# A change to a kernel

A Trainium2 kernel in raw Bass. Each change is traced through the code before it is run; then its result is given, and at the end why.

## The inputs

From the reference program:

~~~python
D_MODEL = 1024
BATCH = 1
SEQ = 512
DEPTH = 1
GRID_W = 64
MEM_LEN = 256
HEAD_DIM = 64
N_Q_HEADS = D_MODEL // HEAD_DIM
N_KV_HEADS = 4
GQA_GROUP = N_Q_HEADS // N_KV_HEADS
Q_WIDTH = N_Q_HEADS * HEAD_DIM
KV_WIDTH = N_KV_HEADS * HEAD_DIM
N_FOURIER_GROUPS = 4
FOURIER_GROUP_DIM = 128
FOURIER_WIDTH = N_FOURIER_GROUPS * FOURIER_GROUP_DIM
IN_WIDTH = Q_WIDTH + 2 * KV_WIDTH + FOURIER_WIDTH + 2 * D_MODEL
ROPE_AXIS_DIM = HEAD_DIM // 2
ROPE_THETA = 10000.0
Q_BLOCK = 128
N_CROSS_HEADS = 4
CROSS_HEAD_DIM = 64
CROSS_WIDTH = N_CROSS_HEADS * CROSS_HEAD_DIM
D_FF = 2816
RMS_EPS = 1e-6
kernel_name = "hybrid_fnet_axial_gqa_macaron_encoder"
_drawn_inputs = setup_inputs
def setup_inputs(seed: int = 0) -> dict:
    key = jax.random.key(seed)
    ks = iter(jax.random.split(key, 32))
    f32 = jnp.float32
    def dense(shape):
        return jax.random.normal(next(ks), (DEPTH,) + shape, f32) * (shape[0] ** -0.5)
    def gain(shape):
        return 1.0 + 0.1 * jax.random.normal(next(ks), shape, f32)
    return {
        "x": jax.random.normal(next(ks), (BATCH, SEQ, D_MODEL), f32),
        "mem": jax.random.normal(next(ks), (BATCH, MEM_LEN, D_MODEL), f32),
        "g_ffn1": gain((DEPTH, D_MODEL)),
        "w1_gate": dense((D_MODEL, D_FF)),
        "w1_up": dense((D_MODEL, D_FF)),
        "w1_down": dense((D_FF, D_MODEL)),
        "g_mix": gain((DEPTH, D_MODEL)),
        "w_in": dense((D_MODEL, IN_WIDTH)),
        "q_gain": gain((DEPTH, HEAD_DIM)),
        "k_gain": gain((DEPTH, HEAD_DIM)),
        "w_fourier_branch": dense((FOURIER_WIDTH, D_MODEL)),
        "w_attn_branch": dense((Q_WIDTH, D_MODEL)),
        "w_out": dense((D_MODEL, D_MODEL)),
        "g_cross": gain((DEPTH, D_MODEL)),
        "g_mem": gain((DEPTH, D_MODEL)),
        "w_cq": dense((D_MODEL, CROSS_WIDTH)),
        "w_ck": dense((D_MODEL, CROSS_WIDTH)),
        "w_cv": dense((D_MODEL, CROSS_WIDTH)),
        "w_co": dense((CROSS_WIDTH, D_MODEL)),
        "g_ffn2": gain((DEPTH, D_MODEL)),
        "w2_gate": dense((D_MODEL, D_FF)),
        "w2_up": dense((D_MODEL, D_FF)),
        "w2_down": dense((D_FF, D_MODEL)),
        "g_final": gain((D_MODEL,)),
    }
def setup_inputs(seed=0):
    import zlib
    import numpy as np
    out = dict(_drawn_inputs(seed))
    spreads = {}
    factors = {'q_gain': 8.0, 'k_gain': 8.0, 'g_cross': 5.5, 'g_mem': 3.931, 'g_ffn2': 5.153}
    for name, (base, spread) in spreads.items():
        noise = np.random.default_rng([zlib.crc32(name.encode()), seed]).standard_normal(out[name].shape)
        drawn = base * np.exp(spread * noise) if base else spread * noise
        out[name] = __import__('jax').numpy.asarray(drawn.astype(out[name].dtype))
    for name, factor in factors.items():
        out[name] = (out[name] * factor).astype(out[name].dtype)
    return out
~~~

## The kernel

This version passes the check below. Parts that the changes do not touch are left out, as marked.

~~~python
from contextlib import ExitStack
import numpy as np
import concourse.bass as bass
from concourse import mybir
ACT = mybir.ActivationFunctionType
ALU = mybir.AluOpType
AX = mybir.AxisListType
F32 = mybir.dt.float32
F32R = mybir.dt.float32r
P = 128
TOKENS = 512
D_MODEL = 1024
D_TILES = D_MODEL // P
MEM_LEN = 256
HEAD_DIM = 64
N_HEADS = 16
N_KV = 4
N_CROSS = 4
# ... lines 19 to 21 left out
PAIRS = D_TILES // 2
GROUPS = 4
EPS = 1e-6
SCALE = HEAD_DIM ** -0.5
COLS = 2 * P
CHUNK = D_TILES * COLS
# ... lines 28 to 35 left out
C_OUT = C_BRANCH + 4 * PAIRS
C_CK = C_OUT + PAIRS
C_CQ, C_CV, C_CO = C_CK + 1, C_CK + 2, C_CK + 3
# ... lines 39 to 42 left out
def encoder_block(nc, xT, memT, stream, gains, head_gains, rope, channel_dft, identity, outT):
    with ExitStack() as ctx:
# ... lines 45 to 55 left out
        row_factor = at("row_factor", [P, TOKENS], 64)
        square_sum = at("square_sum", [P, TOKENS], 66)
        SM = 68
# ... lines 59 to 65 left out
        ch_hi = at("ch_hi", [P, 2 * P], SM + 4, F32R)
        ch_lo = at("ch_lo", [P, 2 * P], SM + 5, F32R)
        row_max = at("row_max", [P, 2, 4], SM + 6)
        T = SM + 6.25
        newton = at("newton", [P, TOKENS], T + 2)
        neg_half = at("neg_half", [P, TOKENS], T + 4)
# ... lines 72 to 76 left out
        V = T + 12
# ... lines 78 to 84 left out
        f_lo = at("f_lo", [P, GROUPS, TOKENS], V + 56, F32R)
        f_hi = at("f_hi", [P, GROUPS, TOKENS], V + 64, F32R)
        v_tok = at("v_tok", [P, 4, N_KV * HEAD_DIM], V + 88)
# ... lines 88 to 92 left out
        hneg_half = at("hneg_half", [P, 2, TOKENS], V + 112)
# ... lines 94 to 110 left out
        a_hi = at("a_hi", [P, GROUPS, TOKENS], V + 72, F32R)
        a_lo = at("a_lo", [P, GROUPS, TOKENS], V + 80, F32R)
# ... lines 113 to 118 left out
        q1 = [at(f"q1_{b}", [P, TOKENS], q_at[b], F32R) for b in range(4)]
# ... lines 120 to 129 left out
        cross_q = at("cross_q", [P, 2, TOKENS], V + 32)
# ... lines 131 to 141 left out
        ps_a, ps_b, ps_c, ps_d = (psum(f"ps_{c}") for c in "abcd")
        stat = ps_d[:, 1, :]
# ... lines 144 to 155 left out
        chunk_used = sem("chunk_used")
        FREE = 1
        def sems(tag, *steps):
            return {step: sem(f"{tag}_{step}") for step in steps}
# ... lines 160 to 172 left out
        norms = {"ffn1": Norm(0, 0, 0), "mix": Norm(1, 0, 0), "cross": Norm(2, 1, 1), "ffn2": Norm(3, 2, 2),
# ... lines 174 to 176 left out
        pr = sems("proj", "out", "v_turned", "v_tok", "y_full", "y_hi", "f_hi", "f_lo", "a_full",
                  "a_hi", "a_lo")
        hd = sems("head", "sq", "sq_hi", "sq_lo", "stat", "neg_half", "root", "y_sq", "t_mul", "factor",
# ... lines 180 to 183 left out
        cr = sems("cr", "k_out", "q_out", "v_out", "co_hi", "co_lo", "co_tile")
# ... lines 185 to 190 left out
        def convert_hi(act, b, q, cols=CHUNK, first=False):
            act.wait_ge(raw_loaded[b], 16 * q + 16)
            if not first:
                act.wait_ge(chunk_used, 2 * q + b - 1)
            nc.scalar.activation(w_hi[b][:, 0:cols], raw[b][:, 0:cols], ACT.Copy).then_inc(w_hi_made, 1)
        def convert_lo(dve, b, q, cols=CHUNK):
            dve.wait_ge(w_hi_made, 2 * q + b + 1)
            nc.vector.tensor_tensor(w_lo[b][:, 0:cols], raw[b][:, 0:cols],
                                    w_hi[b][:, 0:cols].bitcast(F32), ALU.subtract).then_inc(w_lo_made, 1)
        def product(out, w, x, start, stop):
            nc.tensor.matmul(out, w[0], x[0], start=start, stop=False)
            nc.tensor.matmul(out, w[0], x[1], start=False, stop=False)
            return nc.tensor.matmul(out, w[1], x[0], start=False, stop=stop)
        def weight(b, k, m, cols=COLS):
            s = slice(k * cols + m * P, k * cols + (m + 1) * P)
            return w_hi[b][:, s], w_lo[b][:, s]
        def part(pair, k, cols=slice(None)):
# ... lines 208 to 221 stand in the diff
                return self.buffers[i // self.per_kv % len(self.buffers)]
            def half(self, i):
                return slice(HEAD_DIM * (i % 2), HEAD_DIM * (i % 2) + HEAD_DIM)
        main = Attention("main", N_HEADS, TOKENS, kq[:, 2:10, :], kq[:, 2:10, :], kq[:, 0:2, :], v_tok[:, :, :],
                         kv_main, N_HEADS // N_KV, p_main)
        cross = Attention("crossatt", N_CROSS, MEM_LEN, cross_q[:, :, :], cross_o[:, :, :], cross_k[:, :, :],
# ... lines 228 to 235 stand in the diff
            def load(b, q, cols=CHUNK, first=False):
                if not first:
                    sp.wait_ge(w_lo_made, 2 * q + b - 1)
                sp.dma_start(raw[b][:, 0:cols], stream[2 * q + b, :, 0:cols]).then_inc(raw_loaded[b], 16)
            def ffn_stream(c0):
# ... lines 241 to 249 left out
            half = CHUNK // 2
            for p in range(PAIRS):
                sp.dma_start(h[:, 2 * p:2 * p + 2, :], xT[:, 2 * p:2 * p + 2, :]).then_inc(x_loaded[p], 16)
                if p == 0:
                    sp.dma_start(raw[0][:, 0:half], stream[0, :, 0:half]).then_inc(first_half["loaded"], 16)
# ... lines 255 to 275 left out
        def _(pool):
# ... lines 277 to 298 left out
            def minus(out, a, hi):
                return nc.gpsimd.tensor_tensor(out, a, hi.bitcast(F32), ALU.subtract)
            def low_parts(at_):
                for i in range(at_.heads):
# ... lines 303 to 307 left out
                    if at_ is main and i % 4 == 1 and i // 4 + 1 < N_KV:
                        g = i // 4 + 1
                        k1, k2, v1, v2 = at_.buffers[g % 2]
# ... lines 311 to 333 left out
        def _(act):
            def copy(out, in_, scale=1.0):
                return nc.scalar.activation(out, in_, ACT.Copy, scale=scale)
# ... lines 337 to 385 left out
            for d in range(D_TILES):
# ... lines 387 to 389 left out
                if d == 4:
                    act.wait_ge(raw_loaded[0], 16)
                    copy(w_hi[0][:, CHUNK // 2:], raw[0][:, CHUNK // 2:]).then_inc(w_hi_made, 1)
# ... lines 393 to 398 left out
            act.wait_ge(chunk_used, C_IN)
            act.dma_start(rope_cos[:, :], rope[0]).then_inc(rope_loaded, 16)
            act.dma_start(rope_sin[:, :], rope[1]).then_inc(rope_loaded, 16)
            root(norms["mix"])
            def square_heads(s):
                act.wait_ge(pr["out"], s + 1 if s == 0 else s + 2)
                if s >= 1:
                    act.wait_ge(hd["stat"], s)
                nc.scalar.activation(hsq[:, :, :], kq[:, 2 * s:2 * s + 2, :], ACT.Square).then_inc(hd["sq"], 1)
# ... lines 408 to 413 stand in the diff
                inverse_root(hrsq[:, :, :], hneg_half[:, :, :]).then_inc(hd["root"], 1)
                act.wait_ge(hd["root"], s + 1)
                nc.scalar.activation(hnewton[:, :, :], hrsq[:, :, :], ACT.Square).then_inc(hd["y_sq"], 1)
            q0 = C_IN // 2
            act.wait_ge(consts_loaded, 48)
            copy(ch_hi[:, :], ch_raw[:, :]).then_inc(ch_hi_made, 1)
            convert_hi(act, 0, q0 + 1)
            square_heads(0)
            convert_hi(act, 1, q0 + 1)
# ... lines 423 to 428 stand in the diff
            copy(f_hi[:, 0:2, :], f_t[:, 0:2, :]).then_inc(pr["f_hi"], 1)
            head_root(4)
            act.wait_ge(pr["out"], 8)
            copy(f_hi[:, 2:4, :], f_t[:, 2:4, :]).then_inc(pr["f_hi"], 1)
            def k_high(at_, g):
                k1, k2, v1, v2 = at_.buffers[g % len(at_.buffers)]
                source = at_.k_tiles[at_.half(g), g // 2, :]
                if g >= len(at_.buffers):
                    act.wait_ge(at_.s["pv"], at_.per_kv * (g - 1))
                copy(k1[LOW, :], source).then_inc(at_.s["k_hi"], 1)
                copy(k1[HIGH, :], source).then_inc(at_.s["k_hi"], 1)
                copy(k2[LOW, :], source).then_inc(at_.s["k_hi"], 1)
            def v_high(at_, g):
                k1, k2, v1, v2 = at_.buffers[g % len(at_.buffers)]
                values = at_.v_rows[:, :, HEAD_DIM * g:HEAD_DIM * (g + 1)]
                copy(v1[:, :, LOW], values).then_inc(at_.s["v_hi"], 1)
                copy(v1[:, :, 2 * HEAD_DIM:], values).then_inc(at_.s["v_hi"], 1)
            def q_high(at_, i):
                source = at_.q_tiles[at_.half(i), i // 2, :]
# ... lines 448 to 454 stand in the diff
            def exponentials(at_, i):
                for j in range(at_.pairs):
                    act.wait_ge(at_.s["st_full"], at_.pairs * i + j + 1)
                    if i >= 1:
                        act.wait_ge(at_.s["p_lo"], at_.pairs * (i - 1) + j + 1)
                    two = slice(2 * j, 2 * j + 2)
                    nc.scalar.activation(at_.p_raw[:, two, :], st_pair(at_, i, j)[:, :, :], ACT.Exp, scale=SCALE)\
                        .then_inc(at_.s["p"], 1)
                if at_.pairs == 2:
# ... lines 464 to 466 left out
                    copy(p_hi[i % 2][:, 2:4, :], at_.p_raw[:, 2:4, :]).then_inc(at_.s["p_hi1"], 1)
            def invert(at_, i):
                e = at_.half(i)
                act.wait_ge(at_.s["pv"], i + 1)
                nc.scalar.activation(denom[e, :], pv_bank[at_.half(i + 1), :], ACT.Ln).then_inc(at_.s["log_denom"], 1)
                act.wait_ge(at_.s["log_denom"], i + 1)
                nc.scalar.activation(denom[e, :], denom[e, :], ACT.Exp, scale=-1.0).then_inc(at_.s["inv_denom"], 1)
            def attention(at_, before_last):
                for i in range(at_.heads):
                    if i >= 2:
                        invert(at_, i - 2)
                    exponentials(at_, i)
                    if i + 1 < at_.heads:
                        shift_in(at_, i + 1)
                    if i + 3 < at_.heads:
                        q_high(at_, i + 3)
                    if at_ is main and i % 4 == 1 and i // 4 + 1 < N_KV:
                        k_high(at_, i // 4 + 1)
                        v_high(at_, i // 4 + 1)
                    if at_ is main and i == 1:
                        convert_hi(act, 1, C_BRANCH // 2)
                invert(at_, at_.heads - 2)
                before_last()
                invert(at_, at_.heads - 1)
            act.preload_act_table_set("natural_log_exp_and_others")
            for tt in range(4):
                act.wait_ge(pr["y_full"], tt + 1)
                copy(y_hi[:, tt, :], y_pipes[tt].rearrange("p a b -> p (a b)")).then_inc(pr["y_hi"], 1)
            convert_hi(act, 1, q0 + 4)
            act.wait_ge(hd["roped"], 5)
            k_high(main, 0)
            for i in range(3):
                q_high(main, i)
            act.wait_ge(pr["v_tok"], 1)
            v_high(main, 0)
            convert_hi(act, 0, C_BRANCH // 2, BRANCH_K[0] * COLS)
# ... lines 503 to 509 stand in the diff
                    copy(x_hi[:, k, :], h[:, k, :], gain[:, 1, k:k + 1]).then_inc(br["x_hi"], 1)
            attention(main, lambda: split_x(range(4)))
            split_x(range(4, D_TILES))
            act.preload_act_table(ACT.Sigmoid)
            act.wait_ge(main.s["o"], N_HEADS)
            for half in range(2):
                s = slice(4 * half, 4 * half + 4)
                copy(o_hi[:, s, :], main.out_tiles[:, s, :]).then_inc(br["o_hi"], 1)
            def branch(m, last):
                q = C_BRANCH // 2 + 2 * m
                convert_hi(act, 0, q + 1)
                act.wait_ge(br["gf_out"], m + 1 + FREE)
                nc.scalar.activation(gf_t[:, :, :], gf_t[:, :, :], ACT.Sigmoid).then_inc(br["sig_f"], 1)
                convert_hi(act, 1, q + 1)
                act.wait_ge(br["ga_out"], m + 1 + FREE)
# ... lines 525 to 539 left out
            for p in range(PAIRS):
# ... lines 541 to 545 left out
                if p == 0:
                    act.wait_ge(mm["neg_half"], 1)
                    inverse_root(mrsq[:, :], mneg_half[:, :]).then_inc(mm["root"], 1)
                else:
                    act.wait_ge(mm["normed"], 1)
                    for k in range(*((0, 4), (4, 8), (8, 8))[p - 1]):
                        copy(mem_hi[:, k, :], mem[:, k, :], gain[:, 5, k:k + 1]).then_inc(mm["hi"], 1)
            root(n)
            act.preload_act_table_set("natural_log_exp_and_others")
            convert_hi(act, 0, C_CK // 2 + 1)
# ... lines 556 to 574 stand in the diff
                for m in range(2):
                    refresh(n, 3, 2 * p + m, m, n.at(f"h_new{m}", p + 1))
            convert_hi(act, 1, C_CK // 2 + 2)
            ffn("ffn2", "final", C_FFN2, 4, True)
            root(norms["final"])
        @block.vector
        def _(dve):
            def tt(out, a, b, op):
                return nc.vector.tensor_tensor(out, a, b, op)
            def minus(out, a, hi):
                return tt(out, a, hi.bitcast(F32), ALU.subtract)
            def clear(n):
                nc.vector.memset(square_sum[:, :], 0.0).then_inc(n["summed"], 1)
            def low(n, gain_row, d):
                dve.wait_ge(*n.at("x_hi", d + 1))
                nc.vector.scalar_tensor_tensor(x_lo[:, d, :], h[:, d, :], gain[:, gain_row, bass.ds(d, 1)],
                                               x_hi[:, d, :].bitcast(F32), ALU.mult, ALU.subtract)\
                    .then_inc(n["x_lo"], 1)
# ... lines 593 to 600 left out
            def residual(n, d, m, bank, factor):
                nc.vector.scalar_tensor_tensor(h[:, d, :], bank, factor, h[:, d, :], ALU.mult, ALU.add)\
                    .then_inc(n[f"h_new{m}"], 1)
            def half_mean(out, sums, count):
                return nc.vector.tensor_scalar(out, sums, -0.5 / count, -0.5 * EPS, ALU.mult, ALU.add)
# ... lines 606 to 619 left out
            rf = wide(row_factor[:, :])
# ... lines 621 to 661 left out
            half = CHUNK // 2
            for d in range(D_TILES):
# ... lines 664 to 666 left out
                if d == 4:
                    dve.wait_ge(w_hi_made, 1)
                    minus(w_lo[0][:, half:], raw[0][:, half:], w_hi[0][:, half:]).then_inc(w_lo_made, 1)
# ... lines 670 to 677 left out
            factor(norms["mix"])
            def project_out(u, b, out):
                dve.wait_ge(chunk_used, C_IN + u + 1)
                tt(out, pipes[b][:, :, :], rf, ALU.mult).then_inc(pr["out"], 1)
            def square_low(s):
                dve.wait_ge(hd["sq_hi"], s + 1)
                minus(hsq_lo[:, :, :], hsq[:, :, :], hsq_hi[:, :, :]).then_inc(hd["sq_lo"], 1)
            def f_low(half):
                s = slice(2 * half, 2 * half + 2)
# ... lines 687 to 698 stand in the diff
                    f_low(1)
                dve.wait_ge(hd["t_mul"], s + 1)
                nc.vector.scalar_tensor_tensor(hrsq[:, :, :], hnewton[:, :, :], 1.5, hrsq[:, :, :],
                                               ALU.add, ALU.mult).then_inc(hd["factor"], 1)
                dve.wait_ge(hd["factor"], s + 1)
                if s >= 1:
                    dve.wait_ge(hd["mul"], 2 * s)
                nc.vector.scalar_tensor_tensor(normed[:, :, :], kq[:, 2 * s:2 * s + 2, :], head_gain[:, s:s + 1],
                                               hrsq[:, :, :], ALU.mult, ALU.mult).then_inc(hd["scaled"], 1)
                if s >= 1:
                    dve.wait_ge(hd["roped"], s)
                dve.wait_ge(hd["scaled"], s + 1)
                nc.vector.stream_shuffle(shuffled[:, :, :], normed[:, :, :], [(i + 16) % 32 for i in range(32)])\
                    .then_inc(hd["shuffled"], 1)
            project_out(0, 0, kq[:, 0:2, :])
            convert_lo(dve, 0, q0 + 1)
            square_low(0)
            dve.wait_ge(ch_hi_made, 1)
            minus(ch_lo[:, :], ch_raw[:, :], ch_hi[:, :]).then_inc(ch_lo_made, 1)
            project_out(1, 1, v_t[:, :, :])
            convert_lo(dve, 1, q0 + 1)
            for u in range(2, 6):
# ... lines 721 to 730 stand in the diff
            norm_heads(4)
            def k_low(at_, g):
                k1, k2, v1, v2 = at_.buffers[g % len(at_.buffers)]
                e = at_.half(g)
                dve.wait_ge(at_.s["k_hi"], 3 * (g + 1))
                minus(k1[HIGH, :], at_.k_tiles[e, g // 2, :], k1[e, :]).then_inc(at_.s["k_all"], 1)
            def v_low(at_, g):
                k1, k2, v1, v2 = at_.buffers[g % len(at_.buffers)]
                dve.wait_ge(at_.s["v_hi"], 2 * (g + 1))
# ... lines 740 to 755 stand in the diff
                                               row_max[:, i % 2, :].unsqueeze(2).to_broadcast([P, 4, P]),
                                               ALU.mult, ALU.mult).then_inc(at_.s["diag"], 1)
            def probabilities(at_, i):
                if i >= 2:
                    dve.wait_ge(at_.s["pv"], i - 1)
                dve.wait_ge(at_.s["p"], at_.pairs * i + 1)
                nc.vector.tensor_copy(p_hi[i % 2][:, 0:2, :], at_.p_raw[:, 0:2, :]).then_inc(at_.s["p_hi0"], 1)
            def normalize(at_, i):
                e = at_.half(i)
                dve.wait_ge(at_.s["inv_denom"], i + 1)
                tt(at_.out_tiles[e, i // 2, :], pv_bank[e, :], denom[e, :], ALU.mult).then_inc(at_.s["o"], 1)
            def attention(at_, before_last):
                for i in range(at_.heads):
                    later = i + 2 < at_.heads
                    if i >= 2:
                        normalize(at_, i - 2)
                    probabilities(at_, i)
# ... lines 773 to 782 stand in the diff
                before_last()
                normalize(at_, at_.heads - 1)
            for tt_ in range(4):
                dve.wait_ge(pr["y_hi"], tt_ + 1)
                minus(y_lo[:, tt_, :], y_pipes[tt_].rearrange("p a b -> p (a b)"), y_hi[:, tt_, :])\
# ... lines 788 to 799 stand in the diff
            v_low(main, 0)
            convert_lo(dve, 0, C_BRANCH // 2, BRANCH_K[0] * COLS)
# ... lines 802 to 808 stand in the diff
                    nc.vector.scalar_tensor_tensor(x_lo[:, k, :], h[:, k, :], gain[:, 1, k:k + 1],
                                                   x_hi[:, k, :].bitcast(F32), ALU.mult, ALU.subtract)\
                        .then_inc(br["x_lo"], 1)
            attention(main, lambda: split_x(range(4)))
            split_x(range(4, D_TILES))
            for half in range(2):
                s = slice(4 * half, 4 * half + 4)
                dve.wait_ge(br["o_hi"], half + 1)
                minus(o_lo[:, s, :], main.out_tiles[:, s, :], o_hi[:, s, :]).then_inc(br["o_lo"], 1)
            def branch(m, last):
                q = C_BRANCH // 2 + 2 * m
                convert_lo(dve, 0, q + 1)
                dve.wait_ge(chunk_used, 2 * q + 2)
                tt(gf_t[:, :, :], ps_b[:, :, :], rf, ALU.mult).then_inc(br["gf_out"], 1)
                convert_lo(dve, 1, q + 1)
                dve.wait_ge(br["sig_f"], m + 1)
                tt(gf_t[:, :, :], ps_a[:, :, :], gf_t[:, :, :], ALU.mult).then_inc(br["yf"], 1)
                dve.wait_ge(chunk_used, 2 * q + 3)
# ... lines 827 to 849 left out
            for p in range(PAIRS):
# ... lines 851 to 859 left out
                if p == 0:
                    dve.wait_ge(mm["stat"], 1)
                    half_mean(mneg_half[:, :], ps_a[:, 0, 0:MEM_LEN], D_MODEL).then_inc(mm["neg_half"], 1)
                    dve.wait_ge(mm["neg_half"], 1)
                    refine(mrsq[:, :], mrsq[:, :], mneg_half[:, :], mnewton[:, :], mm["root"], mm["newton"],
                           mm["factor"])
                    tt(mem[:, :, :], mem[:, :, :], wide(mrsq[:, :], D_TILES), ALU.mult).then_inc(mm["normed"], 1)
                else:
                    for k in range(*((0, 4), (4, 8), (8, 8))[p - 1]):
                        dve.wait_ge(mm["hi"], k + 1)
                        nc.vector.scalar_tensor_tensor(mem_lo[:, k, :], mem[:, k, :], gain[:, 5, k:k + 1],
                                                       mem_hi[:, k, :].bitcast(F32), ALU.mult, ALU.subtract)\
                            .then_inc(mm["lo"], 1)
            factor(n)
            dve.wait_ge(chunk_used, C_CK + 1)
            nc.vector.tensor_copy(cross_k[:, :, :], ps_a[:, :, 0:MEM_LEN]).then_inc(cr["k_out"], 1)
            convert_lo(dve, 0, C_CK // 2 + 1)
# ... lines 877 to 908 stand in the diff
            factor(n)
            for d in range(D_TILES):
                nc.vector.scalar_tensor_tensor(final_t[:, d, :], h[:, d, :], gain[:, 4, d:d + 1],
                                               row_factor[:, :], ALU.mult, ALU.mult).then_inc(out_ready, 1)
        @block.tensor
        def _(pe):
            def sum_rows(n):
                pe.wait_ge(*n.at("summed", D_TILES + 1))
                nc.tensor.matmul(stat, ones[:, :], square_sum[:, :], start=True, stop=True).then_inc(n["stat"], 1)
            def project(b, out, chunk):
                pe.wait_ge(w_lo_made, chunk + 1)
                for m in range(2):
# ... lines 921 to 927 stand in the diff
                    if halves and k == D_TILES // 2:
# ... lines 929 to 939 stand in the diff
                    project(0, ps_a, c0 + 2 * j)
                    pe.wait_ge(f["up_out"], j)
                    project(1, ps_b, c0 + 2 * j + 1)
                down0 = c0 + 2 * FF_PAIRS
                with pe.Fori(0, PAIRS) as p:
                    for i in range(4):
# ... lines 946 to 956 left out
                        last.then_inc(chunk_used, 1)
            for reader in (norm_sems["h_new0"], norm_sems["h_new1"], hd["neg_half"], br["yf"], br["ya"], br["gf_out"],
                           br["ga_out"]):
                pe.sem_inc(reader, FREE)
            pe.wait_ge(consts_set, 6)
            ffn("ffn1", "mix", C_FFN1)
            def head_sums(s):
                pe.wait_ge(hd["sq_lo"], s + 1)
                pe.wait_ge(hd["neg_half"], s + FREE)
                for m in range(2):
                    nc.tensor.matmul(ps_c[:, m, :], head_ones[:, :], hsq_hi[:, m, :], start=True, stop=False)
# ... lines 968 to 974 stand in the diff
            pe.wait_ge(consts_loaded, 48)
            pe.wait_ge(pr["out"], 2)
            for kt in range(4):
                for m in range(2):
                    last = nc.tensor.transpose(ps_d[:, kt // 2, (kt % 2) * COLS + m * P:(kt % 2) * COLS + (m + 1) * P],
                                               v_t[:, m, kt * P:(kt + 1) * P], ident[:, :])
            last.then_inc(pr["v_turned"], 1)
            head_sums(0)
            with pe.Fori(0, 2) as t:
                for b in (1, 0):
                    s = 2 * t + 2 - b
                    pe.wait_ge(pr["out"], s + 1)
                    project(b, pipes[b], C_IN + 2 + s)
                    head_sums(s)
            pe.wait_ge(pr["out"], 6)
            project(1, ps_b, C_IN + 7)
            def scores(at_, i, j):
# ... lines 992 to 1003 stand in the diff
                if i >= 1:
                    pe.wait_ge(at_.s["shift_in"], i)
                nc.tensor.matmul(shift_bank, pick[:, :], diag[:, :, :], start=True, stop=True)\
                    .then_inc(at_.s["shift"], 1)
            def turned_scores(at_, i):
                k1, k2, v1, v2 = at_.kv(i)
                pe.wait_ge(at_.s["shift_in"], i + 1)
                pe.wait_ge(at_.s["q_lo"], i + 1)
                for j in range(at_.pairs):
                    if at_ is main and i == 0:
                        pe.wait_ge(pr["a_lo"], j + 1)
                    if at_.pairs * i + j >= 2:
                        pe.wait_ge(at_.s["p"], at_.pairs * i + j - 1)
                    for t in range(2):
                        s = slice((2 * j + t) * P, (2 * j + t + 1) * P)
                        bank = st_pair(at_, i, j)[:, t, :]
                        nc.tensor.matmul(bank, k1[:, s], q1[i % 4][:, :], start=True, stop=False)
                        last = nc.tensor.matmul(bank, k2[:, s], q2[i % 4][:, :], start=False, stop=True)
                    last.then_inc(at_.s["st_full"], 1)
            def values(at_, i, j):
                k1, k2, v1, v2 = at_.kv(i)
                e = slice(HEAD_DIM * (i % 2), HEAD_DIM * (i % 2) + P)
                if j == 0:
                    pe.wait_ge(at_.s["v_all"], 2 * (i // at_.per_kv) + 2)
                    if i >= 1:
                        pe.wait_ge(at_.s["o"], i)
                pe.wait_ge(at_.s["p_lo"], at_.pairs * i + j + 1)
                for kt in (2 * j, 2 * j + 1):
                    last = product(pv_bank, (v1[:, kt, e], v2[:, kt, e]), part((p_hi[i % 2], p_lo[i % 2]), kt),
                                   kt == 0, kt == 2 * at_.pairs - 1)
                if j == at_.pairs - 1:
                    last.then_inc(at_.s["pv"], 1)
            def attention(at_, before_last):
                pe.wait_ge(at_.s["consts"], 4 * len(at_.buffers))
                for i in range(at_.heads):
                    turned_scores(at_, i)
# ... lines 1040 to 1046 stand in the diff
                before_last()
# ... lines 1048 to 1061 stand in the diff
                       (1, 0): lambda: scores(main, 1, 0),
                       (1, 1): lambda: scores(main, 1, 1)}
            for i in range(2):
                pe.wait_ge(w_lo_made, C_DFT + i + 1)
# ... lines 1066 to 1074 stand in the diff
                        last.then_inc(chunk_used, 1)
                    if i == 1 and g % 2 == 1:
                        last.then_inc(pr["a_full"], 1)
                    if (i, g) in between:
                        between[i, g]()
            pe.drain().then_inc(chunk_used, 1)
            def first_fourier_branch():
                pe.wait_ge(main.s["row_max"], 2 * N_HEADS)
                fourier_branch(C_BRANCH)
            def fourier_branch(c):
# ... lines 1085 to 1088 left out
                last.then_inc(chunk_used, 1)
# ... lines 1090 to 1117 left out
            def out_pair(p, b):
# ... lines 1119 to 1130 left out
                last.then_inc(chunk_used, 1)
            out_pair(0, 0)
            pe.wait_ge(mm["sum"], 1)
            pe.wait_ge(br["yf"], PAIRS + FREE)
            nc.tensor.matmul(ps_a[:, 0, 0:MEM_LEN], ones[:, :], msum[:, :], start=True, stop=True)\
                .then_inc(mm["stat"], 1)
            for p in range(1, PAIRS):
                out_pair(p, p % 2)
            pe.wait_ge(mm["lo"], D_TILES)
            pe.wait_ge(w_lo_made, C_CK + 1)
            pe.wait_ge(mm["factor"], 1)
            for m in range(2):
                for k in range(D_TILES):
# ... lines 1144 to 1152 stand in the diff
                for k in range(D_TILES):
                    s = slice(k * COLS, (k + 1) * COLS)
                    last = product(ps_c[:, mt, 0:COLS], part((mem_hi, mem_lo), k, slice(mt * P, (mt + 1) * P)),
                                   (w_hi[0][:, s], w_lo[0][:, s]), k == 0, k == D_TILES - 1)
                return last
# ... lines 1158 to 1169 stand in the diff
                pe.wait_ge(cr["co_lo"], k + 1)
                for d in tiles:
                    last = product(co_banks[d], weight(1, k, d, D_MODEL), part((co_hi, co_lo), k), k == 0, k == 1)
                    if k == 1:
# ... lines 1174 to 1180 stand in the diff
            pe.wait_ge(cross.s["p"], N_CROSS)
            co(0, range(4, 6))
            pe.wait_ge(cross.s["o"], N_CROSS)
            co(0, range(6, D_TILES))
            co(1, range(D_TILES))
            pe.drain().then_inc(chunk_used, 1)
# ... lines 1187 to 1228 left out
def kernel(**inputs):
# ... lines 1230 to 1233 left out
    heads = np.stack([a["k_gain"][0]] + [a["q_gain"][0]] * 7, axis=1)
# ... lines 1235 to 1254 left out
~~~

## The check

Each version is built for the chip and then run in the instruction-level simulator with its race detector on. The run must end, and the outputs must be finite and agree with the reference within bounds. A version can fail by a data race, a semaphore race, a deadlock, NaN or inf, wrong values, a read of memory that it has not written, or a refusal by the build. The simulator fills memory that was never written with NaN and refuses most reads of bytes that still belong to an earlier tile.

## Change 1, to the kernel above

~~~diff
--- before.py
+++ after.py
@@ -208,14 +208,16 @@
             return pair[0][:, k, cols], pair[1][:, k, cols]
         x_parts = (x_hi, x_lo)
         pipes = (ps_a, ps_b)
-        y_pipes = (ps_b, ps_c, ps_a, ps_d)
+        y_pipes = (ps_c, ps_d, ps_a, ps_b)
+        dft_pipes = (ps_c, ps_b)
         co_banks = [ps[:, m, :] for ps in (ps_a, ps_b, ps_c, ps_d) for m in range(2)]
         class Attention:
             def __init__(self, tag, heads, keys, q_tiles, out_tiles, k_tiles, v_rows, buffers, per_kv, p_raw):
                 self.heads, self.keys, self.pairs = heads, keys, keys // (2 * P)
+                self.steps = 2 * keys // TOKENS
                 self.q_tiles, self.out_tiles, self.k_tiles, self.v_rows = q_tiles, out_tiles, k_tiles, v_rows
                 self.buffers, self.per_kv, self.p_raw = buffers, per_kv, p_raw
-                self.s = sems(tag, "consts", "k_hi", "k_all", "v_hi", "v_all", "q_hi", "q_lo", "s_full",
+                self.s = sems(tag, "consts", "k_hi", "k_all", "v_hi", "v_all", "q_hi", "q_hi2", "q_lo", "s_full",
                               "row_max", "diag", "shift", "shift_in", "st_full", "p", "p_hi0", "p_hi1", "p_lo", "pv",
                               "log_denom", "inv_denom", "o")
             def kv(self, i):
@@ -228,8 +230,11 @@
                           cross_v[:, :, :], kv_cross, 1, p_cross)
         LOW, HIGH = slice(0, HEAD_DIM), slice(HEAD_DIM, P)
         pv_bank, shift_bank = ps_d[:, 0, :], ps_d[:, 1, :]
+        def score_tiles(at_, j):
+            n = 2 * TOKENS // at_.keys
+            return range(n * j, n * j + n), ps_a.rearrange("p a (c k) -> p (a c) k", k=at_.keys)
         def st_pair(at_, i, j):
-            return (ps_b, ps_c)[j if at_.pairs == 2 else i % 2]
+            return dft_pipes[j if at_.pairs == 2 else 1 - i % 2]
         block = ctx.enter_context(nc.Block())
         @block.sync
         def _(sp):
@@ -408,6 +413,11 @@
                 act.wait_ge(hd["sq"], s + 1)
                 copy(hsq_hi[:, :, :], hsq[:, :, :]).then_inc(hd["sq_hi"], 1)
             def head_root(s):
+                act.wait_ge(hd["stat"], s + 1)
+                if s >= 1:
+                    act.wait_ge(hd["t_mul"], s)
+                nc.scalar.activation(hneg_half[:, :, :], ps_c[:, :, :], ACT.Copy, bias=-0.5 * EPS,
+                                     scale=-0.5 / HEAD_DIM).then_inc(hd["neg_half"], 1)
                 act.wait_ge(hd["neg_half"], s + 1 + FREE)
                 if s >= 1:
                     act.wait_ge(hd["scaled"], s)
@@ -423,6 +433,10 @@
             for u in range(2, 6):
                 convert_hi(act, u % 2, q0 + u // 2 + 1)
                 square_heads(u - 1)
+                if u == 2:
+                    act.wait_ge(pr["v_turned"], 1)
+                    copy(v_tok[:, :, :].rearrange("p a b -> p (a b)"),
+                         ps_d[:, :, :].rearrange("p a b -> p (a b)")).then_inc(pr["v_tok"], 1)
                 head_root(u - 2)
             convert_hi(act, 0, q0 + 4)
             act.wait_ge(pr["out"], 7)
@@ -448,7 +462,6 @@
                 if i >= 4:
                     act.wait_ge(at_.s["st_full"], at_.pairs * (i - 3))
                 copy(q1[i % 4][LOW, :], source).then_inc(at_.s["q_hi"], 1)
-                copy(q1[i % 4][HIGH, :], source).then_inc(at_.s["q_hi"], 1)
             def shift_in(at_, i):
                 act.wait_ge(at_.s["shift"], i + 1)
                 copy(q2[i % 4][HIGH, :], shift_bank[HIGH, :]).then_inc(at_.s["shift_in"], 1)
@@ -503,7 +516,7 @@
             shift_in(main, 0)
             for half in range(2):
                 act.wait_ge(pr["a_full"], half + 1)
-                copy(a_hi[:, 2 * half:2 * half + 2, :], y_pipes[half][:, :, :]).then_inc(pr["a_hi"], 1)
+                copy(a_hi[:, 2 * half:2 * half + 2, :], dft_pipes[half][:, :, :]).then_inc(pr["a_hi"], 1)
             def split_x(tiles):
                 act.wait_ge(main.s["pv"], N_HEADS - (tiles[0] == 0))
                 for k in tiles:
@@ -556,19 +569,21 @@
             act.wait_ge(cr["k_out"], 1)
             for g in range(N_CROSS):
                 k_high(cross, g)
-            act.wait_ge(cr["q_out"], 1)
             for i in range(3):
+                act.wait_ge(cr["q_out"], i // 2 + 1)
                 q_high(cross, i)
+            convert_hi(act, 1, C_CK // 2 + 1)
             shift_in(cross, 0)
             act.wait_ge(cr["v_out"], 1)
             for g in range(N_CROSS):
                 v_high(cross, g)
-            convert_hi(act, 1, C_CK // 2 + 1)
-            convert_hi(act, 0, C_CK // 2 + 2)
             def co_high(k):
                 act.wait_ge(cross.s["o"], 2 * k + 2)
                 copy(co_hi[:, k, :], cross_o[:, k, :]).then_inc(cr["co_hi"], 1)
-            attention(cross, lambda: co_high(0))
+            def before_last():
+                co_high(0)
+                convert_hi(act, 0, C_CK // 2 + 2)
+            attention(cross, before_last)
             co_high(1)
             n = norms["ffn2"]
             for p in range(PAIRS):
@@ -687,12 +702,10 @@
                 dve.wait_ge(pr["f_hi"], half + 1)
                 minus(f_lo[:, s, :], f_t[:, s, :], f_hi[:, s, :]).then_inc(pr["f_lo"], 1)
             def norm_heads(s):
-                dve.wait_ge(hd["stat"], s + 1)
-                half_mean(hneg_half[:, :, :], ps_c[:, :, :], HEAD_DIM).then_inc(hd["neg_half"], 1)
-                dve.wait_ge(hd["neg_half"], s + 1 + FREE)
                 if s == 4:
                     f_low(0)
                     project_out(7, 1, f_t[:, 2:4, :])
+                dve.wait_ge(hd["neg_half"], s + 1 + FREE)
                 dve.wait_ge(hd["y_sq"], s + 1)
                 tt(hnewton[:, :, :], hnewton[:, :, :], hneg_half[:, :, :], ALU.mult).then_inc(hd["t_mul"], 1)
                 if s == 4:
@@ -721,10 +734,6 @@
                 project_out(u, u % 2, kq[:, 2 * u - 2:2 * u, :])
                 convert_lo(dve, u % 2, q0 + u // 2 + 1)
                 square_low(u - 1)
-                if u == 2:
-                    dve.wait_ge(pr["v_turned"], 1)
-                    nc.vector.tensor_copy(v_tok[:, :, :].rearrange("p a b -> p (a b)"),
-                                          ps_d[:, :, :].rearrange("p a b -> p (a b)")).then_inc(pr["v_tok"], 1)
                 norm_heads(u - 2)
             project_out(6, 0, f_t[:, 0:2, :])
             convert_lo(dve, 0, q0 + 4)
@@ -740,16 +749,23 @@
                 values = at_.v_rows[:, :, HEAD_DIM * g:HEAD_DIM * (g + 1)]
                 minus(v2[:, :, LOW], values, v1[:, :, LOW]).then_inc(at_.s["v_all"], 1)
                 minus(v2[:, :, 2 * HEAD_DIM:], values, v1[:, :, LOW]).then_inc(at_.s["v_all"], 1)
+            def q_high(at_, i):
+                if i >= 4:
+                    dve.wait_ge(at_.s["st_full"], at_.pairs * (i - 3))
+                nc.vector.tensor_copy(q1[i % 4][HIGH, :], at_.q_tiles[at_.half(i), i // 2, :])\
+                    .then_inc(at_.s["q_hi2"], 1)
             def q_low(at_, i):
+                dve.wait_ge(at_.s["q_hi"], i + 1)
+                dve.wait_ge(at_.s["q_hi2"], i + 1)
                 e = at_.half(i)
-                dve.wait_ge(at_.s["q_hi"], 2 * (i + 1))
                 minus(q2[i % 4][LOW, :], at_.q_tiles[e, i // 2, :], q1[i % 4][e, :]).then_inc(at_.s["q_lo"], 1)
             def row_maxima(at_, i, j):
-                dve.wait_ge(at_.s["s_full"], 2 * i + j + 1)
-                nc.vector.tensor_reduce(row_max[:, i % 2, 2 * j:2 * j + 2], ps_a[:, :, 0:at_.keys], AX.X, ALU.max)\
+                tiles, bank = score_tiles(at_, j)
+                dve.wait_ge(at_.s["s_full"], at_.steps * i + j + 1)
+                nc.vector.tensor_reduce(row_max[:, i % 2, tiles[0]:tiles[-1] + 1], bank, AX.X, ALU.max)\
                     .then_inc(at_.s["row_max"], 1)
             def diagonal(at_, i):
-                dve.wait_ge(at_.s["row_max"], 2 * i + 2)
+                dve.wait_ge(at_.s["row_max"], at_.steps * (i + 1))
                 if i >= 1:
                     dve.wait_ge(at_.s["shift"], i)
                 nc.vector.scalar_tensor_tensor(diag[:, :, :], wide(ident[:, :], 4), -1.0,
@@ -773,10 +789,13 @@
                     if later:
                         row_maxima(at_, i + 2, 0)
                     if i + 3 < at_.heads:
+                        q_high(at_, i + 3)
+                    if later:
+                        if at_.steps == 2:
+                            row_maxima(at_, i + 2, 1)
+                        diagonal(at_, i + 2)
+                    if i + 3 < at_.heads:
                         q_low(at_, i + 3)
-                    if later:
-                        row_maxima(at_, i + 2, 1)
-                        diagonal(at_, i + 2)
                     if at_ is main and i == 1:
                         convert_lo(dve, 1, C_BRANCH // 2)
                 normalize(at_, at_.heads - 2)
@@ -788,12 +807,15 @@
                     .then_inc(pr["out"], 1)
             convert_lo(dve, 1, q0 + 4)
             k_low(main, 0)
+            q_high(main, 0)
             q_low(main, 0)
             row_maxima(main, 0, 0)
             row_maxima(main, 0, 1)
             diagonal(main, 0)
+            q_high(main, 1)
             q_low(main, 1)
             row_maxima(main, 1, 0)
+            q_high(main, 2)
             q_low(main, 2)
             row_maxima(main, 1, 1)
             diagonal(main, 1)
@@ -802,7 +824,7 @@
             for half in range(2):
                 dve.wait_ge(pr["a_hi"], half + 1)
                 s = slice(2 * half, 2 * half + 2)
-                minus(a_lo[:, s, :], y_pipes[half][:, :, :], a_hi[:, s, :]).then_inc(pr["a_lo"], 1)
+                minus(a_lo[:, s, :], dft_pipes[half][:, :, :], a_hi[:, s, :]).then_inc(pr["a_lo"], 1)
             def split_x(tiles):
                 for k in tiles:
                     dve.wait_ge(br["x_hi"], k + 1)
@@ -877,32 +899,39 @@
             for g in range(N_CROSS):
                 k_low(cross, g)
             dve.wait_ge(chunk_used, C_CQ + 1)
-            tt(cross_q[:, :, :], ps_b[:, :, :], rf, ALU.mult).then_inc(cr["q_out"], 1)
-            for i in range(3):
-                q_low(cross, i)
+            for t in range(2):
+                tt(cross_q[:, t, :], ps_b[:, t, :], row_factor[:, :], ALU.mult).then_inc(cr["q_out"], 1)
+                dve.wait_ge(cr["q_out"], t + 1)
+                q_high(cross, 2 * t)
             row_maxima(cross, 0, 0)
-            row_maxima(cross, 0, 1)
             diagonal(cross, 0)
+            q_high(cross, 1)
+            q_low(cross, 0)
+            q_low(cross, 1)
+            convert_lo(dve, 1, C_CK // 2 + 1)
             row_maxima(cross, 1, 0)
-            row_maxima(cross, 1, 1)
             diagonal(cross, 1)
+            q_low(cross, 2)
             dve.wait_ge(chunk_used, C_CV + 1)
             nc.vector.tensor_copy(cross_v[:, :, :], ps_c[:, :, 0:MEM_LEN]).then_inc(cr["v_out"], 1)
             for g in range(N_CROSS):
                 v_low(cross, g)
-            convert_lo(dve, 1, C_CK // 2 + 1)
-            convert_lo(dve, 0, C_CK // 2 + 2)
             def co_low(k):
                 dve.wait_ge(cr["co_hi"], k + 1)
                 minus(co_lo[:, k, :], cross_o[:, k, :], co_hi[:, k, :]).then_inc(cr["co_lo"], 1)
-            attention(cross, lambda: co_low(0))
+            def before_last():
+                co_low(0)
+                convert_lo(dve, 0, C_CK // 2 + 2)
+            attention(cross, before_last)
             co_low(1)
             n = norms["ffn2"]
             clear(n)
-            for d in range(D_TILES):
-                dve.wait_ge(cr["co_tile"], d + 1)
-                residual(n, d, d % 2, co_banks[d], 1.0)
-                low(n, 3, d)
+            for d in range(D_TILES + 1):
+                if d < D_TILES:
+                    dve.wait_ge(cr["co_tile"], d + 1)
+                    residual(n, d, d % 2, co_banks[d], 1.0)
+                if d > 0:
+                    low(n, 3, d - 1)
             convert_lo(dve, 1, C_CK // 2 + 2)
             ffn("ffn2", "final", C_FFN2, 4, True)
             n = norms["final"]
@@ -921,7 +950,7 @@
                     for k in range(D_TILES):
                         last = product(out[:, m, :], weight(b, k, m), part(x_parts, k), k == 0, k == D_TILES - 1)
                 last.then_inc(chunk_used, 1)
-            def project_new(b, out, chunk, n, halves=False):
+            def project_new(b, out, chunk, n, halves=False, sums_after=D_TILES):
                 pe.wait_ge(*((first_half["lo"], 1) if halves else (w_lo_made, chunk + 1)))
                 for k in range(D_TILES):
                     pe.wait_ge(*n.at("x_lo", k + 1))
@@ -929,11 +958,13 @@
                         pe.wait_ge(w_lo_made, chunk + 1)
                     for m in range(2):
                         last = product(out[:, m, :], weight(b, k, m), part(x_parts, k), k == 0, k == D_TILES - 1)
-                last.then_inc(chunk_used, 1)
+                    if k == D_TILES - 1:
+                        last.then_inc(chunk_used, 1)
+                    if k == sums_after - 1:
+                        sum_rows(n)
             def ffn(tag, nxt, c0):
                 f, n = ffns[tag], norms[nxt]
                 project_new(0, ps_a, c0, norms[tag], halves=c0 == 0)
-                sum_rows(norms[tag])
                 project(1, ps_b, c0 + 1)
                 with pe.Fori(1, FF_PAIRS) as j:
                     pe.wait_ge(f["gate_out"], j)
@@ -968,7 +999,6 @@
                     last = nc.tensor.matmul(ps_c[:, m, :], head_ones[:, :], hsq_lo[:, m, :], start=False, stop=True)
                 last.then_inc(hd["stat"], 1)
             project_new(0, ps_a, C_IN, norms["mix"])
-            sum_rows(norms["mix"])
             project(1, ps_b, C_IN + 1)
             pe.wait_ge(pr["out"], 1)
             project(0, ps_a, C_IN + 2)
@@ -992,12 +1022,14 @@
                 k1, k2, v1, v2 = at_.kv(i)
                 if j == 0:
                     pe.wait_ge(at_.s["k_all"], i // at_.per_kv + 1)
-                    pe.wait_ge(at_.s["q_hi"], 2 * (i + 1))
-                if 2 * i + j >= 1:
-                    pe.wait_ge(at_.s["row_max"], 2 * i + j)
-                for t in range(2):
-                    s = slice((2 * j + t) * P, (2 * j + t + 1) * P)
-                    last = nc.tensor.matmul(ps_a[:, t, 0:at_.keys], q1[i % 4][:, s], k1[:, :], start=True, stop=True)
+                    pe.wait_ge(at_.s["q_hi"], i + 1)
+                    pe.wait_ge(at_.s["q_hi2"], i + 1)
+                if at_.steps * i + j >= 1:
+                    pe.wait_ge(at_.s["row_max"], at_.steps * i + j)
+                tiles, bank = score_tiles(at_, j)
+                for t, qt in enumerate(tiles):
+                    last = nc.tensor.matmul(bank[:, t, :], q1[i % 4][:, qt * P:(qt + 1) * P], k1[:, :],
+                                            start=True, stop=True)
                 last.then_inc(at_.s["s_full"], 1)
             def shift(at_, i):
                 pe.wait_ge(at_.s["diag"], i + 1)
@@ -1040,7 +1072,7 @@
                     if i + 1 < at_.heads:
                         shift(at_, i + 1)
                     for j in range(2):
-                        if i + 2 < at_.heads:
+                        if i + 2 < at_.heads and j < at_.steps:
                             scores(at_, i + 2, j)
                         if i >= 1 and j < at_.pairs:
                             values(at_, i - 1, j)
@@ -1048,14 +1080,18 @@
                 for j in range(at_.pairs):
                     values(at_, at_.heads - 1, j)
             pe.wait_ge(ch_lo_made, 1)
-            pe.wait_ge(pr["f_lo"], 2)
             pe.wait_ge(hd["neg_half"], 5 + FREE)
-            for tt_ in range(4):
-                for g in range(GROUPS):
-                    last = product(y_pipes[tt_][:, g // 2, (g % 2) * COLS:(g % 2 + 1) * COLS],
-                                   part((f_hi, f_lo), g, slice(tt_ * P, (tt_ + 1) * P)), (ch_hi[:, :], ch_lo[:, :]),
-                                   True, True)
-                last.then_inc(pr["y_full"], 1)
+            for g0 in (0, 2):
+                pe.wait_ge(pr["f_lo"], g0 // 2 + 1)
+                for tt_ in range(4):
+                    if y_pipes[tt_] is ps_b:
+                        pe.wait_ge(pr["out"], 8)
+                    for g in (g0, g0 + 1):
+                        last = product(y_pipes[tt_][:, g // 2, (g % 2) * COLS:(g % 2 + 1) * COLS],
+                                       part((f_hi, f_lo), g, slice(tt_ * P, (tt_ + 1) * P)), (ch_hi[:, :], ch_lo[:, :]),
+                                       True, True)
+                    if g0 == 2:
+                        last.then_inc(pr["y_full"], 1)
             between = {(0, 1): lambda: scores(main, 0, 0),
                        (0, 2): lambda: scores(main, 0, 1),
                        (0, 3): lambda: shift(main, 0),
@@ -1066,9 +1102,9 @@
                 for g in range(GROUPS):
                     for tt_ in range(4):
                         if i == 0:
-                            pe.wait_ge(pr["out"], 9 + tt_ if g % 2 == 0 or g // 2 == 0 else 12)
+                            pe.wait_ge(pr["out"], 9 + tt_ if g < 2 else 12)
                         s = slice(tt_ * TOKENS, (tt_ + 1) * TOKENS)
-                        last = product(y_pipes[g // 2][:, g % 2, :],
+                        last = product(dft_pipes[g // 2][:, g % 2, :],
                                        part((y_hi, y_lo), tt_, slice(g * COLS + i * P, g * COLS + (i + 1) * P)),
                                        (w_hi[i][:, s], w_lo[i][:, s]), i == 0 and tt_ == 0, i == 1 and tt_ == 3)
                     if g == GROUPS - 1 and i == 0:
@@ -1144,9 +1180,8 @@
                     last = product(ps_a[:, m, 0:MEM_LEN], weight(0, k, m), part((mem_hi, mem_lo), k),
                                    k == 0, k == D_TILES - 1)
             last.then_inc(chunk_used, 1)
-            sum_rows(n)
             pe.wait_ge(br["gf_out"], PAIRS + FREE)
-            project_new(1, ps_b, C_CQ, n)
+            project_new(1, ps_b, C_CQ, n, sums_after=4)
             pe.wait_ge(w_lo_made, C_CV + 1)
             pe.wait_ge(br["ya"], PAIRS + FREE)
             def memory_values(mt):
@@ -1158,12 +1193,10 @@
             memory_values(0)
             pe.wait_ge(cr["k_out"], 1)
             scores(cross, 0, 0)
-            scores(cross, 0, 1)
             memory_values(1).then_inc(chunk_used, 1)
             shift(cross, 0)
             scores(cross, 1, 0)
-            scores(cross, 1, 1)
-            pe.wait_ge(cr["q_out"], 1)
+            pe.wait_ge(cr["q_out"], 2)
             pe.wait_ge(cr["v_out"], 1)
             n = norms["ffn2"]
             def co(k, tiles):
@@ -1174,7 +1207,7 @@
                         last.then_inc(cr["co_tile"], 1)
             def co_early():
                 pe.wait_ge(w_lo_made, C_CO + 1)
-                pe.wait_ge(cross.s["row_max"], 2 * N_CROSS)
+                pe.wait_ge(cross.s["row_max"], N_CROSS)
                 pe.wait_ge(cross.s["p"], N_CROSS - 1)
                 co(0, range(4))
             attention(cross, co_early)
~~~

### Trace

1. The diff, in order.
- Bank order: `y_pipes = (ps_c, ps_d, ps_a, ps_b)`, and the new `dft_pipes = (ps_c, ps_b)`.
- Attention gains `steps` (main 2, cross 1) and semaphore `q_hi2`. `score_tiles` views ps_a as [P, 2, 512] for main and [P, 4, 256] for cross. `st_pair` indexes `dft_pipes`.
- ACT: `head_root` computes `hneg_half` from ps_c; ACT copies ps_d into `v_tok`; `q_high` keeps only the LOW half; a_hi reads `dft_pipes`; the cross prologue and its two conversions move.
- DVE: loses half_mean and the v_tok copy. It gains `q_high` (HIGH half, increments `q_hi2`), new `row_maxima` counts, reordered attention, a cross prologue by tile, and a residual loop skewed by one.
- PE: `sum_rows` moves into `project_new`; score waits change; the channel DFT splits by g0; cross scores shrink to one step.

2. Head statistics on ACT. `head_root(s)` waits `hd["stat"]` s+1, then for s>=1 `t_mul` s, so DVE's read of the old `hneg_half` is over. PE's `head_sums(s)` waits `neg_half` s+FREE: for s=0 this is PE's own FREE, for s=4 it needs four ACT increments, from u=2..5. DVE waits `neg_half` s+1+FREE before `t_mul`. The function is Copy with immediate scale and bias, reading PSUM and writing SBUF fp32; ACTIVATE takes both. The -0.5/64 and -0.5*EPS match the removed helper with `HEAD_DIM`. This chain holds.

3. v_tok on ACT at u=2. It waits `v_turned` 1, which PE posts before `head_sums(0)`. The reader `v_high` waits `v_tok` 1, and DVE's `v_low` waits `v_hi`. Is ps_d rewritten too early by the channel DFT? That waits `neg_half` 5+FREE, from an ACT instruction after the copy; the Trainium skill states that the ACT queue is strict FIFO. Ordered.

4. Channel DFT banks. g0=0 waits `f_lo` 1. DVE issues `f_low(0)` after `project_out(6)` has read ps_a, and `f_hi` 1 follows `act.wait_ge(pr["out"], 7)`. ps_b is guarded by `pe.wait_ge(pr["out"], 8)`, ps_c by `neg_half`. Each product closes its own group before the next start in that bank, so clearing the bits costs nothing.

5. Token DFT. For i=0, g<2 writes ps_c = y_pipes[0], waiting `out` 9 at tt_=0, when y_lo[0] has read it. g>=2 writes ps_b = y_pipes[3], waiting 12. `scores(main, 0, 0)` after g=1 writes ps_a = y_pipes[2]; out 12 was already met at tt_=3. `shift` into ps_d follows as well. The turned scores of head 0 wait `a_lo` j+1 for `dft_pipes[j]`, matching `st_pair`. No overlap remains.

6. Main q halves. DVE runs `q_high(main, 0)` after `k_low(main, 0)`, which waits `k_hi` 3, posted by ACT after `roped` 5, so kq is final. The increments are head 0 → 1, head 1 → 2, head 2 → 3; in attention trip i, head i+3 → i+4. `scores` waits i+1. Trip 1 writes head 4 into q1[0] after `st_full` 2, when head 0's readers are done. The last trip with a head is i=12, head 15, value 16. Head order and count agree here.

7. Could the main reordering deadlock? In trip i DVE waits for scores (i+2, 1). PE reaches it past `values(i-1, 0)`, which needs `o` i-1 (posted at the start of DVE trip i) and `p_lo` from trip i-1. `diagonal(i+2)` waits `shift` i+2, whose `diag` came in trip i-1. `q_low(i+3)` waits ACT's `q_high`, after `shift_in(i+1)`. There is no cycle in the printed lines; the Pool lines are left out.

8. Cross score shapes. 1024/256 gives range(0, 4) over [P, 4, 256]: four matmuls of 256 columns, none crossing a bank. The reduction writes row_max[:, i%2, 0:4]. `scores(cross, 0, 0)` waits `k_out` 1, so ps_a is free. The row_max total is 4, matching `co_early`'s `N_CROSS`. `first_fourier_branch` uses 2*16 with main steps 2. These counts match.

9. Cross q halves on DVE. The loop is
`for t in range(2): tt(cross_q[:, t, :], ...); dve.wait_ge(cr["q_out"], t + 1); q_high(cross, 2 * t)`.
Trip t=0 writes q1[0][HIGH], `q_hi2` = 1. Trip t=1 writes q1[2][HIGH], `q_hi2` = 2. Then `row_maxima(cross, 0, 0)`, `diagonal(cross, 0)`, and only now `q_high(cross, 1)`, writing q1[1][HIGH], `q_hi2` = 3. So value 2 stands for head 2, not head 1.

10. Who reads q1[1]? On PE: `shift(cross, 0)`, then `scores(cross, 1, 0)`, whose matmuls take `q1[1][:, qt*P:(qt+1)*P]` over all 128 partitions. Its waits are:
- `k_all` 2: from `k_low`, ahead of cross_q on DVE.
- `q_hi` 2: ACT's LOW halves of heads 0 and 1.
- `q_hi2` 2: met by head 2's write.
- `row_max` 1: the reduction before `diagonal(cross, 0)`.
Does something earlier on PE close it? `shift(cross, 0)` waits `diag` 1, posted by the DVE instruction just before `q_high(cross, 1)`. `memory_values(1)` waits on nothing later from DVE. `shift_in` is waited only for i>=1 in `shift`, and `q_lo` only in `turned_scores`. No wait orders PE's read after DVE's write of q1[1] partitions 64..127. When `diag` reaches 1, DVE starts the 512-element copy while PE runs one shift matmul and then reads. This is an unordered write and read of SBUF.

11. Do later cross heads share it? `turned_scores(cross, 1)` waits `q_lo` 2, after the write in DVE order. `scores(cross, 2, 0)` waits `q_hi2` 3, when all three are done. Head 3 posts 4. Only head 1's scores are exposed.

12. Cross conversions. `convert_hi(act, 1, C_CK // 2 + 1)` waits `chunk_used` C_CK+2, which the C_CQ projection meets. Moving chunk C_CK+4 into `before_last` needs C_CK+3, posted by `memory_values(1)`; `co_early` needs only `w_lo_made` C_CO+1. `co_high(0)` needs `o` 2, posted by then. No hang.

13. `sum_rows` placement. With `sums_after=4` it writes ps_d bank 1 in the middle of ps_b's group: another bank, so no bits are lost. It waits `summed`, which does not need this projection. The skewed residual loop ends with `low(n, 3, 7)` at d=8, and each `low` still waits `x_hi`. Both stand.

14. Weighing. The one fault is the out-of-order count on `q_hi2` in the cross prologue: PE's head 1 scores read q1[1][HIGH] with no ordering after DVE's copy. It is missing on every schedule, so a race detector should meet it there. So wrong values are less likely to come first. A data race is expected.

Verdict before the run: it fails with a data race (chance of passing: 5 in 100).

### Result

The version failed with a data race.

~~~text
RaceCondition: Single-core race (core 0)
READ(q1_1_119) without proper synchronization with prior op WRITE(q1_1_119) which is DVE instruction #412, but this READ is only synchronized with DVE instructions through #410.
Prior Instruction I-2518 : DVE TensorCopy out=[dt.float32r@q1_1_119_set+32768:[[512, 64], [1, 512]]] in=[dt.float32@cross_q_151_set+65536:[[1024, 64], [1, 512]]]  update:S[crossatt_q_hi2]++1
Current Instruction I-2524 : DVE TensorTensor wait:S[crossatt_q_hi2]>=2 out=[dt.float32r@q2_1_123_set:[[512, 64], [1, 512]]] in=[dt.float32@cross_q_151_set+65536:[[1024, 64], [1, 512]], dt.float32@q1_1_119_set+32768:[[512, 64], [1, 512]]] op=AluOpType.subtract  update:S[crossatt_q_lo]++1
~~~

## Trying a fix

Steps 9 and 10 found it. I-2518 is `q_high(cross, 1)`, the third `crossatt_q_hi2` increment; I-2524 is `q_low(cross, 1)`, a DVE reader that step 11 passed over. Its wait for 2 counts head 2. Increments must follow head order; main's already do.

~~~diff
--- before.py
+++ after.py
@@ -903,8 +903,8 @@
                 tt(cross_q[:, t, :], ps_b[:, t, :], row_factor[:, :], ALU.mult).then_inc(cr["q_out"], 1)
                 dve.wait_ge(cr["q_out"], t + 1)
-                q_high(cross, 2 * t)
+                q_high(cross, t)
             row_maxima(cross, 0, 0)
             diagonal(cross, 0)
-            q_high(cross, 1)
+            q_high(cross, 2)
             q_low(cross, 0)
             q_low(cross, 1)
~~~

Values 1, 2 and 3 of `q_hi2` now stand for heads 0, 1 and 2, so the waits in `scores` and `q_low` both cover the right copy. Head 1 reads tile 0 after `q_out` 1, and head 2 reads tile 1 after `q_out` 2. The number of increments stays 4 and no wait is added, so a new deadlock is unlikely. The moved conversions and the skewed residual loop after this point have not been seen to run. Chance of passing: 88 in 100.

The patched version passed the check.

The pass confirms that with values 1, 2 and 3 posted for heads 0, 1 and 2, the check finds no race at either reader of head 1; the patched version was not run on a chip. It cures the fault and adds no wait. Head order is one way and not a must, as the try put it: in the code of change 1, a wait for 3 by both readers of head 1 would also count its copy. It gives up only the placing of two copies: head 1's now comes before the first reduction, and head 2's after the diagonal. The later conversions and residual loop passed too.

## Why change 1 failed

The rule comes from the message and the code: a counting wait covers only the increments that make up its value and what is ordered before them, and issue order on DVE does not stand in for a wait. Before the change, ACT wrote both halves in head order, and `scores` and `q_low` waited for `q_hi` 2 * (i + 1), so each value waited for named its head; `turned_scores` followed through `q_lo`.

Harm on a chip is not run. `q_low(cross, 0)` lies between the DVE pair, and the Trainium skill's VectorE page reports that one intervening DVE op removed the stale read. The PE read is unordered across engines, but whether it would lose is not settled.

The trace in hindsight. Steps 9 and 10 decided it, and the order of copies in the patched version closes the PE race of step 10 as well.
- Step 11 is false in "Only head 1's scores are exposed": `q_low(cross, 1)` reads `q1[1][HIGH]` on the same wait for 2, and this is the reported pair. Its "after the write in DVE order" speaks of PE's wait for `q_lo` 2, not of this DVE read.
- Step 10 is false in "`shift_in` is waited only for i>=1 in `shift`": `turned_scores` also waits for `shift_in` i + 1. That comes later on PE, so the finding stands.
- Step 14 repeats the narrow view by naming only the PE read.

The doubts about hangs and wrong counts in steps 7, 8 and 12 are settled for the simulator by the patched version; step 7 left the Pool lines open.

To carry over. When producers of several buffers share one counting semaphore and a change issues them out of index order, list which buffer posts each value and compare it with every reader that waits for index + 1, readers on the producer's own engine included.
